# A change to a kernel

A Trainium2 kernel in Tile. Each change is traced through the code before it is run; then its result is given, and at the end why.

## The inputs

From the reference program:

~~~python
D_MODEL = 1024
BATCH = 1
SEQ = 512
DEPTH = 2
N_MIXERS = 2
N_CONV = (DEPTH + 1) // 2
N_ATTN = DEPTH // 2
CONV_WIDTH = 31
N_HEADS = 8
HEAD_DIM = D_MODEL // (2 * N_HEADS)
V_DIM = 2 * HEAD_DIM
Q_BLOCK = 128
NUM_BUCKETS = 32
MAX_EXACT = NUM_BUCKETS // 2
MAX_DISTANCE = 128
D_FF = int(math.ceil(8 * D_MODEL / 3 / 256) * 256)
PLE_DIM = 256
EPS = 1e-6
kernel_name = "hybrid_conformer_diffattn_trunk"
_drawn_inputs = setup_inputs
def setup_inputs(seed: int = 0) -> dict:
    key = jax.random.key(seed)
    ks = iter(jax.random.split(key, 64))
    f32 = jnp.float32
    def nrm(shape, scale):
        return jax.random.normal(next(ks), shape, f32) * scale
    def gain(shape):
        return 1.0 + nrm(shape, 0.05)
    D = D_MODEL
    return {
        "x": nrm((BATCH, SEQ, D), 1.0),
        "p": nrm((DEPTH, BATCH, SEQ, PLE_DIM), 1.0),
        "conv_norm_g": gain((N_CONV, D)),
        "conv_w_pw1": nrm((N_CONV, D, 2 * D), D ** -0.5),
        "conv_b_pw1": nrm((N_CONV, 2 * D), 0.02),
        "conv_dw_w": nrm((N_CONV, CONV_WIDTH, D), CONV_WIDTH ** -0.5),
        "conv_dw_b": nrm((N_CONV, D), 0.02),
        "conv_ln_g": gain((N_CONV, D)),
        "conv_ln_b": nrm((N_CONV, D), 0.02),
        "conv_w_pw2": nrm((N_CONV, D, D), D ** -0.5),
        "conv_b_pw2": nrm((N_CONV, D), 0.02),
        "attn_norm_g": gain((N_ATTN, D)),
        "attn_w_qkv": nrm((N_ATTN, D, 3 * D), D ** -0.5),
        "attn_q_norm_g": gain((N_ATTN, HEAD_DIM)),
        "attn_k_norm_g": gain((N_ATTN, HEAD_DIM)),
        "attn_lambda_q1": nrm((N_ATTN, HEAD_DIM), 0.1),
        "attn_lambda_k1": nrm((N_ATTN, HEAD_DIM), 0.1),
        "attn_lambda_q2": nrm((N_ATTN, HEAD_DIM), 0.1),
        "attn_lambda_k2": nrm((N_ATTN, HEAD_DIM), 0.1),
        "attn_sub_norm_g": gain((N_ATTN, V_DIM)),
        "attn_w_o": nrm((N_ATTN, D, D), D ** -0.5),
        "rel_bias": nrm((NUM_BUCKETS, N_HEADS), 0.5),
        "ffn_norm_g": gain((DEPTH, D)),
        "ffn_w_gate": nrm((DEPTH, D, D_FF), D ** -0.5),
        "ffn_w_up": nrm((DEPTH, D, D_FF), D ** -0.5),
        "ffn_w_down": nrm((DEPTH, D_FF, D), D_FF ** -0.5),
        "ple_norm_g": gain((DEPTH, D)),
        "ple_w_gate": nrm((DEPTH, D, D), D ** -0.5),
        "ple_w_proj": nrm((DEPTH, PLE_DIM, D), PLE_DIM ** -0.5),
    }
def setup_inputs(seed=0):
    import zlib
    import numpy as np
    out = dict(_drawn_inputs(seed))
    spreads = {}
    factors = {'conv_b_pw1': 3.077,
     'conv_ln_b': 3.371,
     'attn_q_norm_g': 3.123,
     'attn_k_norm_g': 3.233,
     'attn_lambda_k1': 2.939,
     'attn_lambda_k2': 4.573,
     'attn_sub_norm_g': 2.749,
     'ple_norm_g': 5.69}
    for name, (base, spread) in spreads.items():
        noise = np.random.default_rng([zlib.crc32(name.encode()), seed]).standard_normal(out[name].shape)
        drawn = base * np.exp(spread * noise) if base else spread * noise
        out[name] = __import__('jax').numpy.asarray(drawn.astype(out[name].dtype))
    for name, factor in factors.items():
        out[name] = (out[name] * factor).astype(out[name].dtype)
    return out
~~~

## The kernel

This version passes the check below. Parts that the changes do not touch are left out, as marked.

~~~python
import math
from functools import partial
from contextlib import ExitStack, nullcontext
import numpy as np
import concourse.bass as bass
import concourse.tile as tile
from concourse import mybir
from concourse._compat import with_exitstack
from concourse.masks import make_identity
F32 = mybir.dt.float32
F32R = mybir.dt.float32r
AF = mybir.ActivationFunctionType
ALU = mybir.AluOpType
AX = mybir.AxisListType
PSUM = bass.MemoryType.PSUM
DRAM = bass.MemoryType.DRAM
P = 128
S = 512
D = 1024
NC = D // P
NH = 8
DH = 64
KW = 31
DFF = 2816
FC = DFF // P
PARTS = [(0, 6), (6, 8), (14, 8)]
EPS = 1e-6
LAMBDA_INIT = 0.8 - 0.6 * math.exp(-0.3 * 1)
NEG = -1.0e30
RW = 640
VEC = {}
_at = 0
for _n, _c in (
    ("conv_g", 8), ("b_pw1", 16), ("dw_b", 8), ("ln_g", 8), ("ln_b", 8), ("b_pw2", 8),
    ("attn_g", 8), ("ffn_g0", 8), ("ffn_g1", 8), ("ple_g0", 8), ("ple_g1", 8),
    ("sub_g", 1), ("q_g", 1), ("k_g", 1),
):
    VEC[_n] = (_at, _c)
    _at += _c
NV = _at
SHIFT = 1
WARM = 9
ALONE = (7,)
CUTS = 2
LO_ON_POOL = (2, 4, 6)
PE_TAPS = (0, 0, 0, 0, 0, 0, 0, 4)
POOL_TAPS = (10, 0, 11, 0, 11, 0, 0, 7)
PHASED = (1, 3, 5, 6)
BETWEEN = ((), (0,), (), (1, 2), (), (3, 4), (), (5,))
BEHIND = ((), (), (), (), (), (), (), (6,))
NPH = 4
FG = P // NPH
LAGS = (KW + NPH - 2) // NPH + 1
LEAD = LAGS - 1
TAPS = []
for _c in range(NC):
    if _c in PHASED:
        TAPS += [(_c, g, m) for g in range(NPH) for m in (0, 4)] + [(_c, None, LAGS - 1)]
    else:
        TAPS += [(_c, j) for j in range(0, PE_TAPS[_c], 4)]
KDUP = "G"
HALVES = slice(0, DH), slice(DH, P)
LT = 2
LA = 4
PACK = True
OPS_AT = (1, 2, 4, 5)
HOOKS = {5: (None,), 6: (1, 3), 7: (0, 2, 4, 5)}
HT = S // 2
PACE1 = ("","s","ss","","","","","","","S","S","Ss","","Sss","sSss","sss","s")
GLO = 1
QKV = (("q", 0, (0, 0, 0, 0)), ("v", 0, (1, 1, 1, 2)), ("q", 1, (1, 1, 1, 2)), ("q", 2, (1, 1, 2, 1)), ("v", 1, (1, 1, 2, 2)), ("q", 3, (1, 1, 1, 1)))
PROJ1 = 16 + 2 + 8 + 2 * FC + 3 * NC + 8 + 4 * len(QKV)
@with_exitstack
def trunk(ctx, tc, xT, xtok, pT, wts, diag, dww, vec, rel, onehot, lamv, out):
    nc = tc.nc
    V, A, G, T = nc.vector, nc.scalar, nc.gpsimd, nc.tensor
    pool = ctx.enter_context(tc.tile_pool(name="sb", bufs=1))
    psum = ctx.enter_context(tc.tile_pool(name="ps", bufs=1, space=PSUM))
    dram = ctx.enter_context(tc.tile_pool(name="dr", bufs=1, space=DRAM))
    uid = [0]
    def sb(shape, tag, bufs, dt=F32):
        uid[0] += 1
        return pool.tile(shape, dt, tag=tag, name=f"{tag}_{uid[0]}", bufs=bufs)
    def ps(tag, bufs, shape=(P, S)):
        uid[0] += 1
        return psum.tile(list(shape), F32, tag=tag, name=f"{tag}_{uid[0]}", bufs=bufs)
    mm = lambda: ps("mm", 4)
    sc = lambda: ps("sc", 2)
    tp = lambda: ps("tp", 2)
    wk = lambda dt=F32, shape=(P, S): sb(list(shape), "wk", 4, dt)
    big = lambda dt=F32, shape=(P, S): sb(list(shape), "big", 5, dt)
    f = lambda ap: ap.bitcast(F32)
    vt = sb([P, 480], "vec", 1)[:, :NV]
    nc.scalar.dma_start(vt, vec)
    def col(name, i=0):
        a, _ = VEC[name]
        return vt[:, a + i : a + i + 1]
# ... lines 98 to 104 left out
    V.memset(meps, DH * EPS)
    t = wk()[:, 0:P]
    h = [sb([P, S], f"h{c}", 1) for c in range(NC)]
    V.memset(t, 1.0)
    V.tensor_copy(ones_r, t)
    t = tp()
    for k in range(WARM):
        T.matmul(t[:, 0:P], ident, ones, start=True, stop=True)
    wnext = [0]
    loaded = [None]
    def weight(n=1024, pieces=1, between=(), eng=V, after=(None, None), home=None, parts=None, bufs=1):
        i = wnext[0]
        wnext[0] += 1
        raw = sb([P, 1024], *(home or ("wraw", 2)))
        hi = sb([P, 1024], *((parts[0], bufs) if parts else ("whi", 4)), F32R)
        lo = sb([P, 1024], *((parts[1], bufs) if parts else ("wlo", 4)), F32R)
        for k in range(pieces):
            cut = slice(k * n // pieces, (k + 1) * n // pieces)
            loaded[0] = nc.sync.dma_start(raw[:, cut], wts[i, :, cut])
            if k < len(between):
                between[k]()
            with tc.issue_after(after[1].ins) if after[1] else nullcontext():
                A.copy(hi[:, cut], raw[:, cut])
            with tc.issue_after(after[0].ins) if after[0] else nullcontext():
                eng.tensor_tensor(lo[:, cut], raw[:, cut], f(hi[:, cut]), ALU.subtract)
        return hi, lo
    def mm3(acc, a, b, first, last, **kw):
        (ah, al), (bh, bl) = a, b
        T.matmul(acc, al, bh, start=first, stop=False, **kw)
        T.matmul(acc, ah, bh, start=False, stop=False, **kw)
        return T.matmul(acc, ah, bl, start=False, stop=last, **kw)
    def weight_in_h(i, c):
        raw = sb([P, 1024], "wraw", 2)
        nc.sync.dma_start(raw, wts[i])
        parts = [], []
        for k in range(2):
            cut = slice(k * S, (k + 1) * S)
            hi, lo = (sb([P, S], f"h{c + 2 * j + k}", 1, F32R) for j in range(2))
            A.copy(hi, raw[:, cut])
            V.tensor_tensor(lo, raw[:, cut], f(hi), ALU.subtract)
            parts[0].append(hi)
            parts[1].append(lo)
        return parts
    def wpart(w, k):
        return tuple(
            t[k // 4][:, (k % 4) * P : (k % 4 + 1) * P] if isinstance(t, list) else t[:, k * P : (k + 1) * P] for t in w
        )
    def both(t):
        return t[:, 0], t[:, 1]
    def row_sums(t):
        s = sb([P, P // 2], "r8", 2)[:, :4]
        V.tensor_reduce(out=s, in_=t.rearrange("p (b k) -> p b k", b=4), op=ALU.add, axis=AX.X)
        return s
    def split_scaled(src, scale, hi, lo):
        A.activation(hi, src, AF.Copy, scale=scale)
        V.scalar_tensor_tensor(lo, src, scale, f(hi), ALU.mult, ALU.subtract)
    class Norm:
        def __init__(self, g, acc_engine=None):
            self.g, self.u = g, []
            self.pool_lo = self.last_hi = None
            self.eng = acc_engine or G
        def split(self, c, home=None):
            hi, lo = home or both(sb([P, 2, S], f"A{c}", 1, F32R))
            split_scaled(h[c], col(self.g, c), hi, lo)
            self.u.append((hi, lo))
        def chunk(self, c):
            self.split(c)
            if c == 0:
                self.acc = sb([P, S], "acc", 1)
                A.activation(self.acc, h[c], AF.Square)
            else:
                sq = wk()
                self.square = A.activation(sq, h[c], AF.Square)
                self.last = self.eng.tensor_tensor(self.acc, self.acc, sq, ALU.add)
        def factors_of(self, sums):
            self.dg = diagonal(rsqrt_cols(sums, 4, 1.0 / D))
        def columns(self):
            t = tp()
            for b in range(4):
                cut = slice(b * P, (b + 1) * P)
                T.transpose(t[:, cut], self.acc[:, cut], ident)
            return rsqrt_cols(row_sums(t), 4, 1.0 / D)
        def diagonal(self):
            r = self.columns()
            rh = sb([P, P // 2], "r8", 2, F32R)[:, :4]
            rl = sb([P, P // 2], "v8", 2)[:, :4]
            V.tensor_copy(rh, r)
            V.tensor_tensor(rl, r, f(rh), ALU.subtract)
            self.dg = diagonal(f(rh), F32R), diagonal(rl, F32R)
        def rows(self):
            r = sb([P, S], "rb", 1)
            self.spread = spread(self.dg)
            last_rows[0] = A.copy(r, self.spread)
            return r
# ... lines 199 to 216 left out
    last_pow = [None]
    def rsqrt_cols(src, n, inv):
        v = sb([P, P // 2], "v8", 2)[:, :8]
        last_v[0] = V.tensor_scalar(v[:, :n], src, inv, EPS, ALU.mult, ALU.add)
        r = sb([P, P // 2], "r8", 2)[:, :8]
        last_pow[0] = G.tensor_tensor(r[:, :n], v[:, :n], mhalf[:, :n], ALU.pow)
        return r[:, :n]
    def diagonal(r, dt=F32):
        dg = wk(dt)
        V.tensor_tensor(
            dg.rearrange("p (b t) -> p b t", b=4),
            ident.unsqueeze(1).to_broadcast([P, 4, P]),
            r.unsqueeze(2).to_broadcast([P, 4, P]),
            ALU.mult,
        )
        return dg
    last_spread, last_rows = [None], [None]
    def spread(dg):
        t = tp()
        if not isinstance(dg, tuple):
            last_spread[0] = T.matmul(t, ones, dg, start=True, stop=True)
            return t
        for i, d in enumerate(dg):
            T.matmul(t, ones_r, d, start=i == 0, stop=i == 1)
        return t
    norm = Norm("conv_g")
    wnext[0] = 4
    def early_home(c):
        if c < 2:
            return both(sb([P, 2, S], f"B{c}", 1, F32R))
        if c < 5:
            return tuple(sb([P, S], f"D{2 * (c - 2) + i}", 1, F32R) for i in range(2))
        tags = ("wth", "wtl") if c < 7 else ("C1", "C1")
        return tuple(sb([P, S], t, 2, F32R) for t in tags)
    raws = [sb([P, 1024], "wraw", 2) for _ in range(2)] + [sb([P, 1024], f"B{i}", 1) for i in (2, 3)]
    first = [tuple(sb([P, 1024], t, 4, F32R) for t in ("whi", "wlo")) for _ in range(4)]
    pieces = slice(0, HT), slice(HT, S), slice(S, 1024)
    whole = slice(0, 1024)
    def load(c):
        nc.sync.dma_start(h[c], xT[c])
    def fetch(i, cut, eng=nc.sync):
        return eng.dma_start(raws[i][:, cut], wts[i, :, cut])
    fetch(1, pieces[0], nc.scalar)
    tokens_in = [sb([P, 2, S], f"B{4 + b}", 1) for b in range(4)]
    def load_tokens(b):
        nc.sync.dma_start(tokens_in[b], xtok[b].rearrange("p (j k) -> p j k", j=2))
# ... lines 263 to 280 left out
        dwt = sb([P, NC * KW], "C4", 2)
# ... lines 282 to 284 left out
    def square(b):
        t = tokens_in[b]
        A.activation(t, t, AF.Square, accum_out=sums_x[:, b : b + 1])
    def first_split(i, cut):
        hi, lo = first[i]
        A.copy(hi[:, cut], raws[i][:, cut])
        V.tensor_tensor(lo[:, cut], raws[i][:, cut], f(hi[:, cut]), ALU.subtract)
    with tc.manual_schedule(engines={V.engine, A.engine}):
# ... lines 293 to 310 left out
        norm.factors_of(sums_x)
    def pfeatures(layer, parts):
        for k, (hi, lo) in enumerate(parts):
            raw = sb([P, 1024], "wraw", 2)[:, :S]
            nc.sync.dma_start(raw, pT[layer, :, k * S : (k + 1) * S])
            A.copy(hi, raw)
            with tc.issue_after(last_part[0].ins) if layer == 0 else nullcontext():
                (G if layer == 0 else V).tensor_tensor(lo, raw, f(hi), ALU.subtract)
        return parts
    last_product = [None]
    def project(ph, m, w, o, step=lambda: None, gate=nullcontext):
        acc = mm()
        for k in range(2):
            with gate():
                last_product[0] = mm3(acc, wpart(w, 2 * (m % 4) + k), ph[k], k == 0, k == 1)
            step()
        last_copy[0] = A.copy(o, acc)
        return o
    last_copy = [None]
    y = [None] * NC
    PAD = KW - 1
# ... lines 332 to 340 left out
    def half(w):
        acc = mm()
        for k in range(NC):
            mm3(acc, wpart(w, k), norm.u[k], k == 0, k == NC - 1)
        return acc
    def wt(c, j):
        return dwt[:, c * KW + j : c * KW + j + 1]
    def after_weights(c):
        return tc.issue_after(pair_loads[c].ins)
    def pe_taps(c):
        acc = accs[c] = sc() if c < NC - 2 else mm()
# ... lines 352 to 362 left out
    def phased_in(c, src):
        d = dram.tile([P, S], F32, tag=f"pi{c}", name=f"pi{c}")
        nc.sync.dma_start(d, src)
        xs = ups[c] = sb([P, NPH, LEAD + P], "C1", 2)
        G.memset(xs[:, :, :LEAD], 0.0)
        for i in range(NPH):
            nc.sync.dma_start(
                xs[i * FG : (i + 1) * FG, :, LEAD:],
                bass.AP(d.tensor, d.offset + i * P, [[S, FG], [FG * S, NPH], [1, P]]),
            )
# ... lines 373 to 389 left out
                both_ = sb([P, 2, 4, P], "C5", 2)
# ... lines 391 to 399 left out
    def phased_taps(c, acc):
        with after_weights(c):
            mats, last = phased_mats(c)
        for g in range(NPH):
            for m in range(LAGS):
                w = last[:, g] if m == LAGS - 1 else mats[g][m // 4][:, m % 4]
                last_tap[0] = T.matmul(
                    acc[:, g * P : (g + 1) * P], w, ups[c][:, g, LEAD - m : LEAD - m + P],
                    start=(m == 0), stop=(m == LAGS - 1),
                )
    def phased_out(c):
        o = big()
        A.copy(o, accs[c])
        d = dram.tile([P, S], F32, tag=f"po{c}", name=f"po{c}")
# ... lines 414 to 421 left out
        def shift():
            V.scalar_tensor_tensor(
                both_[:, 0].rearrange(tok, r=NPH), both_[:, 1].rearrange("p (r n) -> p n r", r=NPH), col("dw_b", c),
                shrow.rearrange(tok, r=NPH), ALU.add, ALU.add,
            )
            y[c] = both_[:, 0]
# ... lines 428 to 436 left out
        up, acc = ups[c], accs[c]
# ... lines 438 to 455 left out
        def taps(js):
            for j in js:
                last = V.scalar_tensor_tensor(sum_, tap(j), wt(c, j), sum_, ALU.mult, ALU.add)
            return last
# ... lines 460 to 490 left out
    macc = sb([P, S], "acc", 1)
# ... lines 492 to 502 left out
        sq = sums["sq"] = wk()
        at = last_factor[0] if c > NC - 3 else outs[c + 1] if c > 3 else None
# ... lines 505 to 508 left out
        def add_square():
            last_sq[0] = G.tensor_tensor(sums["acc"], sums["acc"], sq, ALU.add)
# ... lines 511 to 519 left out
            def late_rest(acc, w, k):
                (ah, al), (bh, bl) = wpart(w, k), norm.u[k]
                T.matmul(acc, ah, bh, start=k == 0, stop=False)
                T.matmul(acc, ah, bl, start=False, stop=False)
                return T.matmul(acc, al, bh, start=False, stop=k == NC - 1)
# ... lines 525 to 539 left out
            ph = pfeatures(0, [(sb([P, S], t, 2, F32R), sb([P, S], t, 2, F32R)) for t in ("wth", "wtl")])
# ... lines 541 to 580 left out
            up = ups[c] = sb([P, S + PAD], "C0", 2)
# ... lines 582 to 590 left out
    pp = []
    pw = [weight(), weight(eng=G, after=(formed, None))]
    def factor(after, acc=None):
# ... lines 594 to 597 left out
            pw.append(sb([P, 2, S], "C4", 2))
# ... lines 599 to 613 left out
    sums["mean"] = tp()
    def turned_blocks(t, src):
        for b in range(4):
            cut = slice(b * P, (b + 1) * P)
            r = T.transpose(t[:, cut], src[:, cut], ident)
        return r
    parts = {}
    with tc.issue_after(last_product[0].ins):
        for n, t, src in (("m0", sc(), macc), ("s0", mm(), sums["acc"]), ("m1", sc(), y[NC - 1]), ("s1", mm(), sums["sq"])):
# ... lines 623 to 632 left out
    def reduced(i, n):
        out = col_sums[:, 4 * i : 4 * i + 4]
        V.tensor_reduce(out=out, in_=parts[n].rearrange("p (b k) -> p b k", b=4), op=ALU.add, axis=AX.X)
        return out
# ... lines 637 to 644 left out
    outer.append(weight(eng=G, after=(last_pow[0], None), home=("C5", 2), parts=("C2", "C3"), bufs=2))
    dg, drow, lrow = wk(), wk(), tp()
    def centre(c):
        V.scalar_tensor_tensor(y[c], sums["mean"], -1.0 / D, y[c], ALU.mult, ALU.add)
    def scaled_by_row(c):
        V.tensor_tensor(y[c], y[c], lrow, ALU.mult)
    def silu(out, c):
        return A.activation(out, y[c], AF.Silu, scale=col("ln_g", c), bias=col("ln_b", c))
    z = []
    def rest(c):
        return V.tensor_tensor(z[c][1], y[c], f(z[c][0]), ALU.subtract)
    with tc.manual_schedule(engines={V.engine, A.engine}):
# ... lines 657 to 677 left out
        for c in range(3, NC + 1):
# ... lines 679 to 686 left out
            if c == 3:
                third = lo, hi
    def linear(n_in, src, consume, group0=1, before=None, after=None, split={}, home=None, given={}, at={}):
        m = 0
        while m < NC:
# ... lines 692 to 718 left out
    norm = Norm("ffn_g0")
    def add_conv(m, acc):
        V.scalar_tensor_tensor(h[m], acc, col("b_pw2", m), h[m], ALU.add, ALU.add)
        norm.chunk(m)
    linear(NC, z, add_conv, 3, split={3: third, 4: (lo, None)}, given=dict(enumerate(outer)))
    def tops(tag):
        return lambda k: [sb([P, 4, HT], tag(k) if isinstance(tag(k), str) else tag(k)[j], 2, F32R) for j in range(2)]
    def lowers(j):
        tags = ("wth", "wtl") if j == 0 else ("bias", "bias")
        return [sb([P, 2, HT], t, 2, F32R) for t in tags]
    class Operands:
        def __init__(self, norm, spare):
            self.norm = norm
            self.tops, self.uppers, lowers = spare()
            self.low = []
            for j in range(2):
                lh, ll = lowers(j)
                self.low += [(lh[:, i], ll[:, i]) for i in range(2)]
            self.at = {n: [None] * 4 for n in ("B11", "B21", "B22", "T1", "T2", "T3", "T4")}
        def chunk(self, k, rb):
            ub = sb([P, 2, S], "B6", 1)
            u1, u2 = both(ub)
            for c, u in ((k, u1), (k + 4, u2)):
                V.scalar_tensor_tensor(u, h[c], col(self.norm.g, c), rb, ALU.mult, ALU.mult)
            (u11, u12), (u21, u22) = ((u[:, :HT], u[:, HT:]) for u in (u1, u2))
            hi1, lo1 = self.low[k]
            A.copy(hi1, u11)
            hi2, lo2 = self.uppers(k)
            A.copy(hi2, u2)
            t = sb([P, 4, HT], "B7", 1)
            V.tensor_tensor(t[:, 0], u12, u11, ALU.subtract)
            V.tensor_tensor(t[:, 1], u22, t[:, 0], ALU.subtract)
            V.tensor_tensor(t[:, 2], u22, u12, ALU.subtract)
            V.tensor_tensor(t[:, 3], u21, t[:, 1], ALU.subtract)
            hi, lo = self.tops(k)
            A.copy(hi, t)
            V.tensor_tensor(lo1, u11, f(hi1), ALU.subtract)
            self.at["B11"][k] = hi1, lo1
            V.tensor_tensor(lo2, u2, f(hi2), ALU.subtract)
            self.at["B21"][k] = hi2[:, :HT], lo2[:, :HT]
            self.at["B22"][k] = hi2[:, HT:], lo2[:, HT:]
            V.tensor_tensor(lo, t, f(hi), ALU.subtract)
            for i in range(4):
                self.at[f"T{i + 1}"][k] = hi[:, i], lo[:, i]
    class Unit:
        def __init__(self, n, first, raws):
            self.n, self.first = n, first
            self.raws = raws
            self.i = wnext[0]
            wnext[0] += 2
            self.w = {}
        def load(self):
            self.raw = []
            for j in range(2):
                raw = sb([P, 2, S], *(("wraw", 2) if self.raws == "wraw" else (f"A{j}", 1)))
                nc.sync.dma_start(raw, wts[self.i + j].rearrange("p (j k) -> p j k", j=2))
                self.raw.append(raw)
            self.sums = sb([P, 2, S], f"A{2 + self.n % 2}", 1)
            self.s3 = sb([P, 2, S], f"A{6 + self.n % 2}", 1)[:, 0]
        def two(self, src, a, b):
            hi, lo = sb([P, 2, S], "whi", 4, F32R), sb([P, 2, S], "wlo", 4, F32R)
            A.copy(hi, src)
            V.tensor_tensor(lo, src, f(hi), ALU.subtract)
            for j, n in enumerate((a, b)):
                self.w[n] = hi[:, j], lo[:, j]
        def prep(self, step):
            (r0, r1), s, s3 = self.raw, self.sums, self.s3
            if step == 0:
# ... lines 787 to 807 left out
            else:
                self.two(r1, "S4", "A22")
        def product(self, acc, w, b, first):
            for k in range(4):
                cut = slice(k * P, (k + 1) * P)
                mm3(acc, tuple(t[:, cut] for t in self.w[w]), self.b[b][k], first and k == 0, k == 3,
                    skip_group_check=True)
# ... lines 815 to 842 left out
        def start(self):
            self.out = big(), big()
        def ready(self, j, k):
            cut = slice(k * HT, (k + 1) * HT)
            src = self.a[:, :HT] if (j, k) == (1, 0) else self.out[j][:, cut]
            A.activation(self.out[j][:, cut], src, AF.Silu)
    class Up(Unit):
        def start(self):
            self.out = wk(), wk()
            self.done = [0, 0]
# ... lines 853 to 866 left out
    def ffn(norm, after, spare):
        rb = None
        ops = Operands(norm, spare)
        def units(n, hid):
            us = []
            for i in range(0, n, 2):
                g, u = Gate(2 * (i // 2), i == 0, "A"), Up(2 * (i // 2) + 1, False, "wraw")
                g.hid = hid
                u.gate, u.at, u.hid = g, i, hid
                us += [g, u]
            for x in us:
                x.b = ops.at
            return us
# ... lines 880 to 909 left out
        for at, (f0, n) in enumerate(PARTS):
# ... lines 911 to 937 left out
            def add(m, acc):
                V.tensor_tensor(h[m], acc, h[m], ALU.add)
                if at == len(PARTS) - 1:
                    after.chunk(m)
            hooks = {}
            if at < len(PARTS) - 1:
                n2 = PARTS[at + 1][1]
                now = wnext[0]
                wnext[0] += NC
                us = units(n2, [None] * n2)
                end = wnext[0]
                wnext[0] = now
                x = us[0]
                for m, steps in HOOKS.items():
                    hooks[m] = partial(lambda steps: [x.load() if k is None else x.prep(k) for k in steps], steps)
            linear(n, hid, add, 2, at=hooks)
            if hooks:
                wnext[0] = end
    def ple(norm, pp, after, last_cuts=1):
        def sums(m, cuts=1):
            w = weight()
            for i in range(cuts):
                cut = slice(i * S // cuts, (i + 1) * S // cuts)
                acc = mm()[:, cut]
                for k in range(NC):
                    mm3(acc, wpart(w, k), tuple(t[:, cut] for t in norm.u[k]), k == 0, k == NC - 1)
                yield m, acc, cut
        def gate(m, acc, cut):
            t = big()[:, cut]
            V.tensor_tensor(t, acc, rb[:, cut], ALU.mult)
            A.activation(t, t, AF.Sigmoid)
            V.tensor_tensor(t, t, pp[m][:, cut], ALU.mult)
            V.tensor_tensor(h[m][:, cut], h[m][:, cut], t, ALU.add)
            after(m, cut)
        first = list(sums(0))
        norm.diagonal()
        second = list(sums(1))
        rb = norm.rows()
        for part in first + second:
            gate(*part)
        for m in range(2, NC):
            for part in sums(m, last_cuts if m == NC - 1 else 1):
                gate(*part)
    def spare0():
        pairs = {1: ("C5", 2), 2: ("C5", 2), 3: ("C4", 2)}
        def uppers(k):
            if k == 0:
                return sb([P, S], "wth", 2, F32R), sb([P, S], "wtl", 2, F32R)
            return both(sb([P, 2, S], *pairs[k], F32R))
        return tops(lambda k: f"C{k}"), uppers, lowers
    n2 = Norm("ple_g0")
    ffn(norm, n2, spare0)
    norm = Norm("attn_g")
    ple(n2, pp, lambda m, cut: norm.chunk(m))
    rl = sb([33, NH], "big", 5)
    V.memset(rl, 1.0)
    oh = sb([33, RW], "C0", 2)
    with tc.issue_after(n2.square.ins):
        nc.scalar.dma_start(rl[0:32, :], rel)
        nc.scalar.dma_start(oh, onehot)
    brow = sb([NH, RW], "C1", 2)
    for k in range(2):
        t = tp()
        T.matmul(t[0:NH, 0 : RW // 2], rl, oh[:, k * (RW // 2) : (k + 1) * (RW // 2)], start=True, stop=True)
        V.tensor_copy(brow[:, k * (RW // 2) : (k + 1) * (RW // 2)], t[0:NH, 0 : RW // 2])
    scr = dram.tile([NH, RW], F32, tag="scr", name="scr")
    nc.scalar.dma_start(scr, brow)
    def bias(hd):
        b = sb([P, S], "bias", 2)
        nc.scalar.dma_start(b, bass.AP(scr.tensor, scr.offset + hd * RW, [[1, P], [1, S]]))
        return b
    lv = wk(F32, (P, 4, DH))
    nc.scalar.dma_start(lv, bass.AP(lamv.tensor, lamv.offset, [[0, P], [DH, 4], [1, DH]]))
    V.tensor_tensor(lv[:, 0:2], lv[:, 0:2], lv[:, 2:4], ALU.mult)
    lam = powers[:, 16:24]
    V.tensor_reduce(out=lam[:, 0:2], in_=lv[:, 0:2], op=ALU.add, axis=AX.X)
    A.activation(lam[:, 0:2], lam[:, 0:2], AF.Exp)
    V.tensor_tensor(lam[:, 2:3], lam[:, 1:2], lam[:, 0:1], ALU.subtract)
    V.tensor_scalar(lam[:, 3:4], lam[:, 2:3], -LAMBDA_INIT, None, ALU.add)
    mlam = lam[:, 3:4]
    gains = lam[:, 4:6]
    V.tensor_scalar(gains[:, 0:1], col("k_g"), float(DH) ** 0.5, None, ALU.mult)
    V.tensor_scalar(gains[:, 1:2], col("sub_g"), (1.0 - LAMBDA_INIT) * math.sqrt(P), None, ALU.mult)
    u = norm.u
    rcol = [None]
    def slab(n=0):
        ws = [weight(eng=G if i < n else V) for i in range(4)]
        return [
            tuple(t[:, j * S : (j + 1) * S] for t in ws[k])
            for k in range(4)
            for j in range(2)
        ]
    def tokens(ws, tb, between=()):
        acc = mm()
        for k in range(NC):
            a = tuple(t[:, tb * P : (tb + 1) * P] for t in u[k])
            mm3(acc, a, ws[k], k == 0, k == NC - 1)
            if k < len(between) and between[k]:
                between[k]()
        if rcol[0] is None:
            r = sb([P, 4], "rcol", 1)
            V.tensor_copy(r, norm.columns())
            rcol[0] = r
        return acc, rcol[0][:, tb : tb + 1]
    val = {}
    def values(s, ws, tb, between):
        acc, r = tokens(ws, tb, between)
        if tb % 2 == 0:
            val[s, tb // 2] = sb([P, 2, S], f"B{2 * s + tb // 2}", 1)
        A.activation(val[s, tb // 2][:, tb % 2], acc, AF.Copy, scale=r)
    qk = {}
    def unit(pair, ws, tb, between):
        if tb == 0:
            qk[pair] = [sb([P, 2, S], f"C{i}", 2, F32R) for i in range(6)]
            for c in range(2):
                with tc.issue_after(n2.last.ins):
                    G.memset(f(qk[pair][4 + c][HALVES[1 - c]]), 0.0)
        acc, r = tokens(ws, tb, between)
        q, sq = big(), wk()
        A.activation(sq, acc, AF.Square, scale=r)
        A.activation(q, acc, AF.Copy, scale=r)
        rs = sb([P, P // 2], "r8", 2)[:, :8]
        V.tensor_reduce(out=rs, in_=sq.rearrange("p (g d) -> p g d", g=8), op=ALU.add, axis=AX.X)
        G.tensor_tensor(rs, rs, meps, ALU.add)
        G.tensor_tensor(rs, rs, mhalf, ALU.pow)
        q3 = q.rearrange("p (g d) -> p g d", g=8)
        G.tensor_tensor(q3, q3, rs.unsqueeze(2).to_broadcast([P, 8, DH]), ALU.mult)
        return pair, tb, q
    def unit_end(pair, tb, q):
        t = tp()
        for i in range(4):
            turned[0] = T.transpose(t[:, i * P : (i + 1) * P], q[:, i * P : (i + 1) * P], ident)
        t4 = t.rearrange("p (h c t) -> p h c t", h=2, c=2)
        cut = slice(tb * P, (tb + 1) * P)
        qs, ks, kl = qk[pair][0:2], qk[pair][2:4], qk[pair][4:6]
        qg, kg = col("q_g"), gains[:, 0:1]
        for c in range(2):
            own, other = HALVES[c], HALVES[1 - c]
            A.activation(qs[c][own, :, cut], t4[own, :, 0], AF.Copy, scale=qg[own])
            A.activation(ks[c][own, :, cut], t4[own, :, 1], AF.Copy, scale=kg[own])
            if KDUP == "A":
                A.activation(ks[c][other, :, cut], t4[own, :, 1], AF.Copy, scale=kg[own])
            else:
                G.tensor_copy(ks[c][other, :, cut], f(ks[c][own, :, cut]))
        for c in range(2):
            own, other = HALVES[c], HALVES[1 - c]
            V.scalar_tensor_tensor(
                qs[c][other, :, cut], t4[own, :, 0], qg[own], f(qs[c][own, :, cut]), ALU.mult, ALU.subtract)
            V.scalar_tensor_tensor(
                kl[c][own, :, cut], t4[own, :, 1], kg[own], f(ks[c][own, :, cut]), ALU.mult, ALU.subtract)
    last_block = [None, None]
    late_e = {}
# ... lines 1090 to 1094 left out
    def stage_s(hd, qb):
# ... lines 1096 to 1098 left out
        n = (qb + 1) * P
        brev = bass.AP(b.tensor, b.offset + (S - 1) - (S - n), [list(b.ap[0]), [-1, n]])
        qs, ks, kl = qk[hd // 2][0:2], qk[hd // 2][2:4], qk[hd // 2][4:6]
        i = hd % 2
        if qb == 0:
            stats[hd] = sb([P, 4, 6], "st", 2)
        es, st = [], stats[hd][:, qb]
        for c in range(2):
            cut = slice(qb * P, (qb + 1) * P)
            if not PACK or n > S // 2:
                acc = sc()
# ... lines 1110 to 1124 left out
                e = sb([P, S], ("acc", "rb")[qb % 2], 1)
# ... lines 1126 to 1137 left out
    def stage_t(hd, qb):
        w_ = state[hd, qb]
        n = (qb + 1) * P
        t = tp()
        for k in range(qb + 1):
            T.transpose(t[:, k * P : (k + 1) * P], w_[:, k * P : (k + 1) * P], ident)
        wt_ = sb([P, S], ("wth", "wtl")[qb % 2], 2)
        last_block[1] = A.copy(wt_[:, :n], t[:, :n])
        state[hd, qb] = wt_
    oacc = {}
    osb = {}
    def stage_a(hd, qb):
        if qb == 0:
            oacc[hd] = mm()
        own = slice(qb * P, (qb + 1) * P)
        for k in range(qb + 1):
            T.matmul(
                oacc[hd][:, own], state[hd, qb][:, k * P : (k + 1) * P],
                val[hd // 4, k // 2][:, k % 2, (hd % 4) * P : (hd % 4 + 1) * P], start=(k == 0), stop=(k == qb),
            )
        if qb % 2 == 1:
            if qb == 1:
                osb[hd] = sb([P, S], f"D{hd % 6}", 1)
            two = slice((qb - 1) * P, (qb + 1) * P)
            V.tensor_copy(osb[hd][:, two], oacc[hd][:, two])
        if qb == 3:
            o_ = osb[hd]
            rs = sb([P, P // 2], "r8", 2)[:, :8]
            e0 = sb([P, 4], "r0", 1)
            A.activation(e0, stats[hd][:, :, 2], AF.Square, scale=math.sqrt(P * EPS))
            sq = wk()
            for k in range(4):
                cut = slice(k * P, (k + 1) * P)
                A.activation(sq[:, cut], o_[:, cut], AF.Square, accum_out=rs[:, k : k + 1])
            G.tensor_tensor(rs[:, 0:4], rs[:, 0:4], e0, ALU.add)
            G.tensor_tensor(rs[:, 0:4], rs[:, 0:4], mhalf[:, 0:4], ALU.pow)
            rs = rs[:, 0:4]
            o3 = o_.rearrange("p (g d) -> p g d", g=4)
            G.tensor_tensor(o3, o3, rs.unsqueeze(2).to_broadcast([P, 4, P]), ALU.mult)
    ot = {}
    def stage_o(hd):
        t = tp()
        for i in range(4):
            T.transpose(t[:, i * P : (i + 1) * P], osb[hd][:, i * P : (i + 1) * P], ident)
        hi, lo = both(sb([P, 2, S], f"A{hd}", 1, F32R))
        split_scaled(t, gains[:, 1:2], hi, lo)
        ot[hd] = (hi, lo)
    todo = [(hd, qb) for hd in range(NH) for qb in range(4)]
    todo.append(todo.pop(todo.index((NH - 2, 3))))
    todo.append(todo.pop(todo.index((NH - 1, 3))))
    stages = []
    for n in range(len(todo) + LA):
        for stage, at in ((stage_s, n), (stage_a, n - LA), (stage_t, n - LT)):
            if 0 <= at < len(todo):
                stages.append((n, partial(stage, *todo[at])))
    taken = [0]
    def take(blocks):
        taken[0] += blocks
        got = [s for n, s in stages if n < taken[0]]
        del stages[: len(got)]
        return got
    rest = [dram.tile([P, S], F32, tag=f"rest{c}", name=f"rest{c}") for c in range(NC)]
    def back(chunks):
        for c in chunks:
            h[c] = sb([P, S], f"h{c}", 1)
            nc.sync.dma_start(h[c], rest[c])
    waiting = None
    for what, at, pace in QKV:
        ws = slab(GLO if at > 0 else 0)
        for tb in range(4):
            between = take(pace[tb])
            between += [None] * (6 - len(between))
            if waiting:
                between.append(partial(unit_end, *waiting))
                waiting = None
            if what == "v":
                values(at, ws, tb, between)
            else:
                waiting = unit(at, ws, tb, between)
            if (what, at, tb) == ("q", 0, 1):
                ph = pfeatures(1, [both(sb([P, 2, S], t, 1, F32R)) for t in ("B4", "B5")])
            elif (what, at, tb) == ("q", 0, 2):
                n = wnext[0]
                wnext[0] = PROJ1
                pw = [weight(parts=("B6", "B7"))]
                wnext[0] = n
            elif (what, at) == ("v", 0):
                for c in (2 * tb, 2 * tb + 1):
                    nc.sync.dma_start(rest[c], h[c])
            elif (what, at, tb) == ("q", 2, 1):
                pw.append(weight_in_h(PROJ1 + 1, 0))
            elif (what, at, tb) == ("q", 2, 2):
                w_o1 = weight_in_h(PROJ1 + 3, 4)
            elif (what, at, tb) == ("q", 3, 1):
                wnext[0] = PROJ1 + 2
                w_o0 = weight(parts=("B0", "B1"))
                wnext[0] = PROJ1 + 4
    unit_end(*waiting)
    done, steps = [0], [0]
    def step():
        steps[0] += 1
        if stages:
            n, s = stages.pop(0)
            s()
        else:
            n = 99
        while done[0] < NH and n >= todo.index((done[0], 3)) + LA + 4 and steps[0] > max(4 * done[0] + 3, 3 * done[0] + 6):
            stage_o(done[0])
            done[0] += 1
    pp = []
    order = [(stage_s, 6, 1), (stage_a, 5, 1), (stage_t, 5, 3), (stage_a, 5, 2), (stage_s, 6, 2),
             (stage_s, 7, 0), (stage_s, 7, 1), (stage_a, 5, 3), (stage_t, 6, 0), (stage_a, 6, 0), (stage_t, 6, 1)]
    rank = {at: i for i, at in enumerate(order)}
    stages.sort(key=lambda s: rank.get((s[1].func, *s[1].args), len(order)))
    products = [0]
    def spaced():
        products[0] += 1
        for kind in PACE1[products[0]]:
            with tc.issue_after(last_product[0].ins) if kind == "S" else nullcontext():
                step()
    def gate():
        return tc.issue_after(last_score[0].ins) if products[0] > 8 else nullcontext()
    step()
    for m in range(NC):
        if m % 2 == 0:
            o2 = sb([P, 2, S], f"C{m // 2 + 2}", 2)
        with tc.issue_after(turned[0].ins) if m == 3 else nullcontext():
            pp.append(project(ph, m, pw[m // 4], o2[:, m % 2], spaced, gate))
    def heads_until(k):
        while done[0] <= k:
            step()
    norm = Norm("ffn_g1")
    back(range(4))
    def add_attn(m, acc):
        if m == 0:
            back(range(4, NC))
        V.tensor_tensor(h[m], acc, h[m], ALU.add)
        norm.chunk(m)
    order = {m: last_block for m in (2, 3, 4, 5)}
    linear(NC, ot, add_attn, 2, heads_until, step, split=order, given={0: w_o0, 1: w_o1})
    def spare1():
        def uppers(k):
            if k == 0:
                return sb([P, S], "wth", 2, F32R), sb([P, S], "wtl", 2, F32R)
            return [sb([P, S], f"D{2 * (k - 1) + j}", 1, F32R) for j in range(2)]
        homes = (("C0", "C0"), ("C1", "C1"), ("C2", "C3"), ("C4", "C5"))
        return tops(lambda k: homes[k]), uppers, lowers
    n2 = Norm("ple_g1")
    ffn(norm, n2, spare1)
    def store(m, cut):
        nc.sync.dma_start(out[m][:, cut], h[m][:, cut])
    ple(n2, pp, store, CUTS)
def _stationary(w):
    k, n = w.shape
    return w.reshape(k // P, P, n // P, P).transpose(2, 1, 0, 3).reshape(n // P, P, k)
def _moving(w):
    return w.reshape(4, 2, P, S).transpose(0, 2, 1, 3).reshape(4, P, 2 * S)
def _onehot():
    i = np.arange(RW)
    n = i - (P - 1)
    m = np.maximum(n, 1).astype(np.float32)
    large = 16 + (np.log(m / np.float32(16)) / np.float32(math.log(8)) * np.float32(16)).astype(np.int32)
    b = np.where(n < 16, np.maximum(n, 0), np.minimum(large, 31))
    oh = np.zeros((33, RW), np.float32)
    keep = n >= 0
    oh[b[keep], i[keep]] = 1.0
    oh[32, ~keep] = NEG
    return oh
def _layout(a):
    def pad(t):
        return np.concatenate([t, np.zeros(t.shape[:2] + (1024 - t.shape[2],), t.dtype)], 2) if t.shape[2] < 1024 else t
# ... lines 1309 to 1312 left out
    def proj(i):
        t = _stationary(a["ple_w_proj"][i])
        return [t[4 * j : 4 * j + 4].transpose(1, 0, 2).reshape(P, 1024) for j in range(2)]
    def ffn(i):
        g, u = _stationary(a["ffn_w_gate"][i]), _stationary(a["ffn_w_up"][i])
        r = []
        for f0, n in PARTS:
            plain = n if f0 == 0 else 0
            for c in range(f0, f0 + plain):
                r += [g[c], u[c]]
            for c in range(f0 + plain, f0 + n, 2):
                r += [g[c], g[c + 1], u[c], u[c + 1]]
            r += list(pad(_stationary(a["ffn_w_down"][i][f0 * P : (f0 + n) * P])))
        return r
# ... lines 1327 to 1331 left out
    for what, at, _ in QKV:
# ... lines 1333 to 1360 left out
    def chunks(v):
        return v.reshape(-1, P).T
    vecs = {
# ... lines 1364 to 1367 left out
        "q_g": np.tile(a["attn_q_norm_g"][0], 2), "k_g": np.tile(a["attn_k_norm_g"][0], 2),
# ... lines 1369 to 1374 left out
        "wts": np.stack(tiles),
# ... lines 1376 to 1382 left out
def kernel(**inputs):
# ... lines 1384 to 1387 left out
    ins = {
        k: nc.dram_tensor(f"in_{k}", v.shape, mybir.dt.from_np(v.dtype), kind="ExternalInput").ap()
        for k, v in arrays.items()
    }
    out = nc.dram_tensor("out_t", (NC, P, S), F32, kind="ExternalOutput").ap()
# ... lines 1393 to 1395 left out
    got = np.asarray(r.results[0]["out_t"])
    return np.ascontiguousarray(got.reshape(D, S).T)[None]
~~~

## The check

Each version is built for the chip and then run in the instruction-level simulator with its race detector on. The run must end, and the outputs must be finite and agree with the reference within bounds. A version can fail by a data race, a semaphore race, a deadlock, NaN or inf, wrong values, a read of memory that it has not written, or a refusal by the build. The simulator fills memory that was never written with NaN and refuses most reads of bytes that still belong to an earlier tile. Tile gives a tile its slot at its first write; tiles of one tag take their slots in the order in which the code first writes them, while other ready work may be reordered; a deadlock over slots is found when the kernel is built.

## Change 1, to the kernel above

~~~diff
--- before.py
+++ after.py
@@ -68,7 +68,7 @@
 HT = S // 2
 PACE1 = ("","s","ss","","","","","","","S","S","Ss","","Sss","sSss","sss","s")
 GLO = 1
-QKV = (("q", 0, (0, 0, 0, 0)), ("v", 0, (1, 1, 1, 2)), ("q", 1, (1, 1, 1, 2)), ("q", 2, (1, 1, 2, 1)), ("v", 1, (1, 1, 2, 2)), ("q", 3, (1, 1, 1, 1)))
+QKV = (("q", 0, ()), ("v", 0, ()), ("q", 1, (1, 1, 2, 2)), ("q", 2, (1, 1, 2, 1)), ("v", 1, (1, 1, 2, 2)), ("q", 3, (1, 1, 1, 1)))
 PROJ1 = 16 + 2 + 8 + 2 * FC + 3 * NC + 8 + 4 * len(QKV)
 @with_exitstack
 def trunk(ctx, tc, xT, xtok, pT, wts, diag, dww, vec, rel, onehot, lamv, out):
@@ -988,7 +988,46 @@
     n2 = Norm("ple_g0")
     ffn(norm, n2, spare0)
     norm = Norm("attn_g")
-    ple(n2, pp, lambda m, cut: norm.chunk(m))
+    mixed = [None] * 4
+    def token_sums(k):
+        g1, g2 = col("attn_g", k), col("attn_g", k + 4)
+        u2 = big()
+        A.activation(u2, h[k + 4], AF.Copy, scale=g2)
+        t = sb([P, 4, HT], f"B{k % 2}", 1)
+        V.scalar_tensor_tensor(t[:, 0], h[k][:, HT:], g1, u2[:, HT:], ALU.mult, ALU.add)
+        V.scalar_tensor_tensor(t[:, 1], h[k][:, :HT], g1, t[:, 0], ALU.mult, ALU.subtract)
+        V.tensor_tensor(
+            t[:, 2:4], t[:, 1:2].to_broadcast([P, 2, HT]), u2.rearrange("p (j t) -> p j t", j=2), ALU.add)
+        if k < 3:
+            tags = ("C0", "C1"), ("C2", "C3"), ("C4", "C5")
+            parts = [tuple(sb([P, 4, HT], x, 2, F32R) for x in tags[k])]
+        else:
+            parts = [tuple(sb([P, 2, HT], x, 2, F32R) for x in ("wth", "wtl")) for _ in range(2)]
+        n = 4 // len(parts)
+        for i, (hi, lo) in enumerate(parts):
+            A.copy(hi, t[:, i * n : (i + 1) * n])
+        for i, (hi, lo) in enumerate(parts):
+            V.tensor_tensor(lo, t[:, i * n : (i + 1) * n], f(hi), ALU.subtract)
+        mixed[k] = [(parts[i // n][0][:, i % n], parts[i // n][1][:, i % n]) for i in range(4)]
+    W = {}
+    def load_block(n, i, tags):
+        W[n] = []
+        for k, tag in enumerate(tags):
+            raw = sb([P, 1024], *tag)
+            nc.sync.dma_start(raw, wts[i + k])
+            W[n].append(raw)
+    SLABS = PROJ1 - 4 * len(QKV)
+    def after_gate(m, cut):
+        norm.chunk(m)
+        if m > 3:
+            token_sums(m - 4)
+        at = {1: ("11", SLABS, ("B2", "B3")), 3: ("21", SLABS + 2, ("B4", "B5")), 5: ("12", SLABS + 4, ("B6", "B7"))}
+        if m in at:
+            n, i, tags = at[m]
+            load_block(n, i, [(t, 1) for t in tags])
+    ple(n2, pp, after_gate)
+    load_block("22", SLABS + 6, [("wraw", 2)] * 2)
+    wnext[0] = SLABS + 8
     rl = sb([33, NH], "big", 5)
     V.memset(rl, 1.0)
     oh = sb([33, RW], "C0", 2)
@@ -1027,6 +1066,11 @@
             for k in range(4)
             for j in range(2)
         ]
+    def factors():
+        if rcol[0] is None:
+            r = sb([P, 4], "rcol", 1)
+            V.tensor_copy(r, norm.columns())
+            rcol[0] = r
     def tokens(ws, tb, between=()):
         acc = mm()
         for k in range(NC):
@@ -1034,10 +1078,6 @@
             mm3(acc, a, ws[k], k == 0, k == NC - 1)
             if k < len(between) and between[k]:
                 between[k]()
-        if rcol[0] is None:
-            r = sb([P, 4], "rcol", 1)
-            V.tensor_copy(r, norm.columns())
-            rcol[0] = r
         return acc, rcol[0][:, tb : tb + 1]
     val = {}
     def values(s, ws, tb, between):
@@ -1046,16 +1086,25 @@
             val[s, tb // 2] = sb([P, 2, S], f"B{2 * s + tb // 2}", 1)
         A.activation(val[s, tb // 2][:, tb % 2], acc, AF.Copy, scale=r)
     qk = {}
+    def open_pair(pair):
+        qk[pair] = [sb([P, 2, S], f"C{i}", 2, F32R) for i in range(6)]
+        for c in range(2):
+            with tc.issue_after(n2.last.ins):
+                G.memset(f(qk[pair][4 + c][HALVES[1 - c]]), 0.0)
     def unit(pair, ws, tb, between):
         if tb == 0:
-            qk[pair] = [sb([P, 2, S], f"C{i}", 2, F32R) for i in range(6)]
-            for c in range(2):
-                with tc.issue_after(n2.last.ins):
-                    G.memset(f(qk[pair][4 + c][HALVES[1 - c]]), 0.0)
+            open_pair(pair)
         acc, r = tokens(ws, tb, between)
-        q, sq = big(), wk()
-        A.activation(sq, acc, AF.Square, scale=r)
-        A.activation(q, acc, AF.Copy, scale=r)
+        return unit_norm(pair, tb, acc, r)
+    def unit_norm(pair, tb, acc, r):
+        sq = wk()
+        if r is None:
+            q = acc
+            A.activation(sq, q, AF.Square)
+        else:
+            q = big()
+            A.activation(sq, acc, AF.Square, scale=r)
+            A.activation(q, acc, AF.Copy, scale=r)
         rs = sb([P, P // 2], "r8", 2)[:, :8]
         V.tensor_reduce(out=rs, in_=sq.rearrange("p (g d) -> p g d", g=8), op=ALU.add, axis=AX.X)
         G.tensor_tensor(rs, rs, meps, ALU.add)
@@ -1183,6 +1232,8 @@
         split_scaled(t, gains[:, 1:2], hi, lo)
         ot[hd] = (hi, lo)
     todo = [(hd, qb) for hd in range(NH) for qb in range(4)]
+    for i, at in enumerate([(0, 0), (0, 1), (1, 0), (1, 1), (0, 2), (0, 3), (1, 2), (1, 3)]):
+        todo[i] = at
     todo.append(todo.pop(todo.index((NH - 2, 3))))
     todo.append(todo.pop(todo.index((NH - 1, 3))))
     stages = []
@@ -1201,29 +1252,107 @@
         for c in chunks:
             h[c] = sb([P, S], f"h{c}", 1)
             nc.sync.dma_start(h[c], rest[c])
-    waiting = None
-    for what, at, pace in QKV:
+    waiting = []
+    def ends():
+        got = [partial(unit_end, *w) for w in waiting]
+        waiting.clear()
+        return got
+    def block_pair():
+        forms = {}
+        def form(n, src):
+            forms[n] = []
+            for raw in src:
+                hi, lo = sb([P, 1024], "whi", 4, F32R), sb([P, 1024], "wlo", 4, F32R)
+                A.copy(hi, raw)
+                V.tensor_tensor(lo, raw, f(hi), ALU.subtract)
+                forms[n] += [(hi[:, j * S : (j + 1) * S], lo[:, j * S : (j + 1) * S]) for j in range(2)]
+        def sums_of(out, a, b, op):
+            for o, x, y_ in zip(out, a, b):
+                G.tensor_tensor(o, x, y_, op)
+        halves = slice(0, HT), slice(HT, S)
+        at = {
+            "A11": [tuple(t[:, halves[0]] for t in u[k]) for k in range(4)],
+            "A12": [tuple(t[:, halves[0]] for t in u[k + 4]) for k in range(4)],
+            "A22": [tuple(t[:, halves[1]] for t in u[k + 4]) for k in range(4)],
+        }
+        for i, n in enumerate(("S1", "S2", "S4", "S3")):
+            at[n] = [mixed[k][i] for k in range(4)]
+        def product(acc, a, b, j, first, between=()):
+            between = list(between)
+            cut = slice(j * P, (j + 1) * P)
+            for k in range(4):
+                mm3(acc, tuple(t[:, cut] for t in at[a][k]), forms[b][k], first and k == 0, k == 3, skip_group_check=True)
+                if between:
+                    between.pop(0)()
+            for step in between:
+                step()
+        for c in range(NC):
+            nc.sync.dma_start(rest[c], h[c])
+        open_pair(0)
+        r = lambda tb: rcol[0][:, tb : tb + 1]
+        form("1", W["11"])
+        sums_of(W["11"], W["12"], W["11"], ALU.subtract)
+        a, x, y_, p1, p5, u2 = ([None] * 2 for _ in range(6))
+        for j in range(2):
+            a[j] = mm()
+            product(a[j], "A11", "1", j, True)
+        form("2", W["21"])
+        sums_of(W["12"], W["22"], W["12"], ALU.subtract)
+        for j in range(2):
+            x[j] = mm()
+            product(x[j], "A12", "2", j, True)
+            if j == 0:
+                factors()
+                for i in range(2):
+                    p1[i] = big()
+                    A.activation(p1[i], a[i], AF.Copy, scale=r(i))
+            V.scalar_tensor_tensor(p1[j], x[j], r(j), p1[j], ALU.mult, ALU.add)
+            waiting.append(unit_norm(0, j, p1[j], None))
+        form("5", W["11"])
+        sums_of(W["11"], W["11"], W["22"], ALU.subtract)
+        for j in range(2):
+            y_[j] = mm()
+            product(y_[j], "S1", "5", j, True)
+            p5[j] = sb([P, S], f"D{2 + j}", 1)
+            A.activation(p5[j], y_[j], AF.Copy, scale=r(2 + j))
+        form("6", W["11"])
+        sums_of(W["11"], W["11"], W["21"], ALU.add)
+        for j in range(2):
+            product(a[j], "S2", "6", j, False, ends() if j == 0 else take(1))
+            u2[j] = sb([P, S], f"D{4 + j}", 1)
+            A.activation(u2[j], a[j], AF.Copy, scale=r(j))
+        form("3", W["22"])
+        val[0, 0] = sb([P, 2, S], "B0", 1)
+        for j in range(2):
+            product(y_[j], "S4", "3", j, False, take(1 if j == 0 else 0))
+            V.scalar_tensor_tensor(val[0, 0][:, j], y_[j], r(j), u2[j], ALU.mult, ALU.add)
+        form("7", W["12"])
+        val[0, 1] = sb([P, 2, S], "B1", 1)
+        for j in range(2):
+            product(a[j], "S3", "7", j, False, take(1))
+            V.scalar_tensor_tensor(val[0, 1][:, j], a[j], r(2 + j), p5[j], ALU.mult, ALU.add)
+        form("4", W["11"])
+        for j in range(2):
+            product(a[j], "A22", "4", j, False)
+            waiting.append(unit_norm(0, 2 + j, a[j], r(2 + j)))
+    block_pair()
+    for what, at, pace in QKV[2:]:
         ws = slab(GLO if at > 0 else 0)
         for tb in range(4):
             between = take(pace[tb])
             between += [None] * (6 - len(between))
-            if waiting:
-                between.append(partial(unit_end, *waiting))
-                waiting = None
+            between += ends()
             if what == "v":
                 values(at, ws, tb, between)
             else:
-                waiting = unit(at, ws, tb, between)
-            if (what, at, tb) == ("q", 0, 1):
+                waiting.append(unit(at, ws, tb, between))
+            if (what, at, tb) == ("q", 1, 0):
                 ph = pfeatures(1, [both(sb([P, 2, S], t, 1, F32R)) for t in ("B4", "B5")])
-            elif (what, at, tb) == ("q", 0, 2):
+            elif (what, at, tb) == ("q", 1, 1):
                 n = wnext[0]
                 wnext[0] = PROJ1
                 pw = [weight(parts=("B6", "B7"))]
                 wnext[0] = n
-            elif (what, at) == ("v", 0):
-                for c in (2 * tb, 2 * tb + 1):
-                    nc.sync.dma_start(rest[c], h[c])
             elif (what, at, tb) == ("q", 2, 1):
                 pw.append(weight_in_h(PROJ1 + 1, 0))
             elif (what, at, tb) == ("q", 2, 2):
@@ -1232,7 +1361,8 @@
                 wnext[0] = PROJ1 + 2
                 w_o0 = weight(parts=("B0", "B1"))
                 wnext[0] = PROJ1 + 4
-    unit_end(*waiting)
+    for end in ends():
+        end()
     done, steps = [0], [0]
     def step():
         steps[0] += 1
~~~

### Trace

1. Hunks in order.
 - `QKV`: pace of the first two entries emptied, q1 becomes (1, 1, 2, 2).
 - `ple` callback: `after_gate` adds `token_sums` (tags big, B0/B1, C0-C5, wth/wtl) and `load_block` (B2-B7, wraw); `wnext` is set to SLABS + 8.
 - `factors()` is split out of `tokens`.
 - `open_pair` and `unit_norm` are split out of `unit`.
 - `todo`: its first eight entries are reordered.
 - `waiting` becomes a list with `ends()`; `block_pair` uses mm banks, whi/wlo, big, D2-D5, B0/B1; the loop runs over `QKV[2:]`; the `pfeatures` and `pw` triggers move to q1; the final ends are looped.

2. Algebra of `token_sums`. With 1/2 for token half and for feature half: t0 = A21 + A22 = S1. t1 = A11 - S1 = -S2. t2 = t1 + A12 = S4. t3 = t1 + A22 = A11 - A21 = S3. The names `("S1", "S2", "S4", "S3")` follow that order, and S2 carries a minus sign. Does the weight side carry it too? W11 becomes B12 - B11 = T1 (form 5), then T1 - B22 = -T2 (form 6), then -T2 + B21 = -T4 (form 4). W12 becomes B22 - B12 = T3 (form 7). So the sixth product has two minus signs that cancel, and the fourth is added as -P4. The outputs are P1+P2, P1+P6+P5+P3, P1+P6+P7+P5 and P1+P6+P7-P4: all four are right. Row factors r(j) and r(2+j) are applied to the matching token half.

3. Weight indices. `_moving` puts feature chunks 2i and 2i+1 in tile i. SLABS + 0, 1 is q with features 0-3; + 2, 3 is q with 4-7; + 4, 5 and + 6, 7 are v. These match "11", "21", "12", "22". The first remaining slab starts at SLABS + 8, which `wnext` is given.

4. PSUM. a[0], a[1], x[0], x[1] fill the four mm banks; y_[0] and y_[1] take over those of x after the Vector reads. `product(..., False)` adds with no start flag to a bank its own first product wrote. The Trainium skill's PSUM page says such a matmul adds where the written bit is set, and each tile has its own 2 KiB bank, so no other start clears it. The `scalar_tensor_tensor` calls take one PSUM tensor and one SBUF tensor, which is allowed. The Pool calls in `sums_of` touch only SBUF.

5. Slots of mixed[3]. Does `stage_t` wait for wth for ever? Two wth tiles are held: S1/S2 and S4/S3. `stage_t(0,0)` is taken in product "7", after "6" has read S2, so the first pair is free by then. C0-C5 have two slots each: one for mixed, one for pair 0; pair 1 opens after the last read of S3.

6. `rcol`. `factors()` runs after x[0]'s product and before the first r(i), so no factor is read early. `norm.acc` is read there, before `stage_s` reuses tag acc.

7. Stats. The tag st has two slots. stats[2] is first written at n = 8, while stats[0] is last read in `stage_a(0,3)` at n = 9. Is that a cycle? The read `A.activation(e0, stats[hd][:, :, 2]...)` needs only stats[0] and r0, not stats[2], and ready work may be reordered. On the printed lines no cycle is shown, although the margin is thinner than before.

8. Order of scores against `unit_end`: who writes qk[0] for tokens 256 to 511, and when? Calls to `take` in `block_pair`:
 - product "6": j = 0 gets `ends()`, which is unit_end for tb 0 and 1; j = 1 gets take(1), taken = 1, stage_s(0,0).
 - product "3": j = 0 take(1), taken = 2, stage_s(0,1); j = 1 take(0), nothing.
 - product "7": take(1) twice. taken = 3 gives stage_s(1,0) and stage_t(0,0); taken = 4 gives stage_s(1,1) and stage_t(0,1).
All of these need only tokens 0-255, which unit_end wrote in product "6". They are sound.
 - product "4": `waiting.append(unit_norm(0, 2 + j, a[j], r(2 + j)))` queues tb 2 and 3. No end is run here.

9. The next loop trip is q1, tb = 0, pace 1. `between = take(pace[tb])` raises taken to 5 and returns n = 4: stage_s(todo[4]), stage_a(0,0), stage_t(1,0). The new list is (0,0), (0,1), (1,0), (1,1), (0,2), ..., so todo[4] = (0, 2). Then `between += [None] * (6 - len(between))` pads to six entries, and `between += ends()` puts unit_end(0,2) and unit_end(0,3) at positions 6 and 7. `tokens` calls `between[k]()` after product k: stage_s(0,2) at k = 0, the two ends at k = 6 and k = 7.

10. What does stage_s(0,2) read? It has n = 384 and `cut = slice(qb * P, (qb + 1) * P)` = 256:384, with qs, ks, kl of pair 0. Some of its lines are left out, but scores for query block 2 need query columns 256:384 and key columns 0:384. Does any other writer supply columns 256:384 first? `open_pair` only does `G.memset(f(qk[pair][4 + c][HALVES[1 - c]]), 0.0)`, half of kl. The qs and ks tiles are written only by `unit_end`, which for tb = 2 is traced later. Tile derives dependencies from trace order, so the later write is ordered behind this read; reordering cannot repair it.

11. Does the old pace have the same gap? There (0,2) was the third block, taken at v0 tb = 2, and unit_end(0,3), the last one, ran in v0 tb = 0. So the old code had all of pair 0 written; the gap comes from this change.

12. Remaining places. val[0,0] and val[0,1] are complete before stage_a(0,0). B4/B5 for `pfeatures` and B6/B7 for `pw` follow the last reads of W21 and W12. D2-D5 are read before osb[2] to osb[5] exist. Interleaving heads 0 and 1 keeps two bias tiles, which fits two slots, and the kernel already scored (6,3) after head 7 had started.

13. Weighing. The algebra, indices and banks hold. The certain fault is in steps 9 and 10: on every schedule the scores of head 0, block 2 read qs and ks columns 256:384 of C tiles in which this tile has written nothing there, in slots that earlier tiles used. The forecast is that the simulator refuses that read before any output can be compared; the slot concern of step 7 is only possible and ranks below it.

Verdict before the run: it reads memory that it has not written, or goes out of bounds (chance of passing: 5 in 100).

### Result

The version read memory that it had not written, or went out of bounds.

~~~text
RuntimeError: Attempt to read data for sbuf tensor C0_906_5557 (id: 779) accessed memory that's potentially conflicting with
  - C0_376_1976 (line 83, id: 325)
  - C0_901_5520 (line 83, id: 776)
~~~

## Trying a fix

Steps 9 and 10 found this. `C0_906_5557` is the first tile of `open_pair(0)`, `qs[0]`; `C0_901_5520` is `oh` (33 partitions, 640 columns), and `C0_376_1976` is an older tile of that slot. Query columns 256:384 of head 0 touch both remains. Cure: `unit_end(0, 2)` before `stage_s(0, 2)`.

~~~diff
--- before.py
+++ after.py
@@ -1334,5 +1334,5 @@
         form("4", W["11"])
         for j in range(2):
-            product(a[j], "A22", "4", j, False)
+            product(a[j], "A22", "4", j, False, ends())
             waiting.append(unit_norm(0, 2 + j, a[j], r(2 + j)))
     block_pair()
~~~

At j = 1 of product "4" `ends()` now holds `unit_end(0, 2)`, so columns 0:384 exist before `stage_s(0, 2)`; `unit_end(0, 3)` still precedes `stage_s(0, 3)`, one trip later. The old code scored (2, 2) with only three ends run, so three suffice. Left over are the thinner `st` slots, where `stats[2]` is first written before the trace reaches the last read of `stats[0]`, and left-out lines of `stage_s`. Chance of passing: 77 in 100.

The patched version passed the check.

The run confirms that tracing `unit_end(0, 2)` in product "4" cures the fault; on a chip the patched version was not run. Nothing of the change is undone and no end is added, but the four transposes of block 2 now stand after the first `k` of `a[1]`'s product. Putting `ends()` ahead of `take(pace[tb])` in the q1, tb 0 trip is another place.

## Why change 1 failed

The rule is the stated check: the simulator refuses most reads of bytes that still belong to an earlier tile, this one among them. A score step must be traced behind every `unit_end` whose columns it reads. Before the change the pace of q0 was all zeros, so no block was scored in that slab, and the last end of pair 0 came in v0 tb 0. A chip would be harmed too (not run): the code computes scores from stale bytes, and Tile orders the later-traced write behind the read.

The trace in hindsight. The forecast was right, and steps 8 to 10 decided it; they hold. The comparison of step 11 holds too: (0, 2) was the third block, at v0 tb 2.

Steps 3, 10 and 12 lean partly on left-out lines (`_layout`, and `stage_s` for the score operands and bias tiles). Step 7's slot doubt on `st` is settled for the build: the patched version keeps the same `todo` and builds. The algebra, tile indices and bank reuse of steps 2 to 4 also pass there in the simulator.

To carry over. When a change reorders work blocks or delays the writers in an interleaved schedule, list for each step the columns it reads and check that their writer is traced earlier, down to the position in the `between` list.
